# A change to a kernel

A Trainium2 kernel in raw Bass. Each change is traced through the code before it is run; then its result is given, and at the end why.

## The inputs

From the reference program:

~~~python
D_MODEL = 1024
BATCH = 1
SEQ = 256
DEPTH = 1
EPS = 1e-6
CONV_WIDTH = 4
N_BRANCHES = 3
GMLP_WIDTH = D_MODEL
GMLP_GROUPS = 8
GMLP_GROUP_DIM = GMLP_WIDTH // GMLP_GROUPS
GMLP_CHUNK = 128
LRU_WIDTH = D_MODEL
LRU_HEADS = 8
LRU_HEAD_DIM = LRU_WIDTH // LRU_HEADS
LRU_C = 8.0
SSD_WIDTH = D_MODEL
SSD_HEAD_DIM = 64
SSD_HEADS = SSD_WIDTH // SSD_HEAD_DIM
SSD_GROUPS = 4
SSD_HEADS_PER_GROUP = SSD_HEADS // SSD_GROUPS
SSD_STATE = 128
SSD_CHUNK = 128
SSD_CONV_DIM = SSD_WIDTH + 2 * SSD_GROUPS * SSD_STATE
MLP_HIDDEN = 4 * D_MODEL
GMLP_IN = 2 * GMLP_WIDTH
LRU_IN = 2 * LRU_WIDTH
SSD_IN = SSD_WIDTH + SSD_CONV_DIM + SSD_HEADS
GATE_IN = N_BRANCHES * D_MODEL
D_IN = GMLP_IN + LRU_IN + SSD_IN + GATE_IN
SPLIT_POINTS = (GMLP_IN,
                GMLP_IN + LRU_IN,
                GMLP_IN + LRU_IN + SSD_WIDTH,
                GMLP_IN + LRU_IN + SSD_WIDTH + SSD_CONV_DIM,
                GMLP_IN + LRU_IN + SSD_IN)
HEAD_DIM = 64
ATT_HEADS = 8
D_FF = 2816
def setup_inputs(seed=0):
    out = dict(first_inputs(seed))
    for name, value in second_inputs(seed + 1).items():
        if name != "x":
            out[name + "_2"] = value
    return out
def setup_inputs(seed=0):
    import zlib
    import numpy as np
    out = dict(_drawn_inputs(seed))
    spreads = {}
    factors = {'lru_b_r': 8.0,
     'lru_b_i': 6.653,
     'rwkv_w2_2': 2.798,
     'rwkv_k_k_2': 2.768,
     'rwkv_lnx_w_2': 3.679,
     'rwkv_lnx_b_2': 22.2,
     'ffn2_post_g_2': 3.543,
     'attn_out_g_2': 2.824,
     'rwkv_r_k_2': 2.892}
    for name, (base, spread) in spreads.items():
        noise = np.random.default_rng([zlib.crc32(name.encode()), seed]).standard_normal(out[name].shape)
        drawn = base * np.exp(spread * noise) if base else spread * noise
        out[name] = __import__('jax').numpy.asarray(drawn.astype(out[name].dtype))
    for name, factor in factors.items():
        out[name] = (out[name] * factor).astype(out[name].dtype)
    return out
~~~

## The kernel

This version passes the check below. Parts that the changes do not touch are left out, as marked.

~~~python
from contextlib import ExitStack
import numpy as np
import concourse.bass as bass
from concourse import mybir
F32 = mybir.dt.float32
F32R = mybir.dt.float32r
BF16 = mybir.dt.bfloat16
ALU = mybir.AluOpType
ACT = mybir.ActivationFunctionType
AX_X = mybir.AxisListType.X
P = 128
T = 256
# ... lines 13 to 24 left out
ATT_HEADS = 8
HD = 64
AB = 4
RC = 64
NRC = T // RC
# ... lines 30 to 35 left out
for _name, _width in (
# ... lines 37 to 41 left out
    ("rwkv_r_k_2", 4), ("rwkv_lnx_w_2", 4), ("rwkv_lnx_b_2", 4), ("attn_out_g_2", 4),
# ... lines 43 to 63 left out
        self.segs, self.mixed, self.tiles, self.rings, self.before = {}, {}, [], [], []
        self.last, self.turn = {}, 0
# ... lines 66 to 69 left out
        self.last[ring] = len(self.rings)
# ... lines 71 to 78 left out
        self.last, self.turn = {}, 1
# ... lines 80 to 144 left out
    return 4 * p + 2 * sum(q < p for q in RENEWED) + i + 2 * (p in RENEWED and i > 2)
def turned_parts(p, i=0):
    return 4 * p + sum(q < p for q in RENEWED) + i + (p in RENEWED)
def turned_block(k, b):
    at = T * (b % 4 // 2)
    return k.slots[2 * (b // 4) + b % 2][:, at:at + T]
BANK_BY_BANK = (0, 2, 1, 3, 4, 6, 5, 7)
TOKENS = np.r_[RC:3 * RC, 0:RC, 3 * RC:T]
SPARE = 24
HIGHEST = 3e38
def tiles(n):
    return ((i, i % RING, i // RING) for i in range(n))
def at(eng, i, size=1):
    return bass.ds(i * size, size)
class Steps:
    def __init__(self, eng, sem):
        self.eng, self.sem, self.n = eng, sem, 0
    def do(self, ins):
        ins.then_inc(self.sem, 1)
        self.n += 1
    def settle(self, back=0):
        self.eng.wait_ge(self.sem, self.n - back)
SMALL_EVENTS = (
    "x_in x_half first_hi half_lo consts_in late_in lru_w_in step_v step_a sq rms_mm rms_sqrt hi_ready lo_ready tiles_used evacuated "
    "act_out op_ready set_up taps ssd_silu conv_done dt_mm dt_scaled sp_z sp_act dt_made rows_mm rows_made "
    "xs_tr xs_ev b_tr b_ev cb_mm cbm xdec st_mm st_ev rb_mm e_exp ex_exp mt ce y_mm y_ev "
    "yz gn_sq gn_mm gn_sqrt gn_inv gn_wide gn_done "
    "v_mm v_gelu v_mean v_sq v_var v_sqrt v_norm rs_turned gws mix_mm "
    "lru_conv ri_mm ri_sig gated_in lru_at lru_q lru_sqrt "
    "hid_t hid_hi acc_done tok_ev tok_sq tok_sd turned op_hi inv_h inv_wide h_root gains_in x_gained "
    "rope_in att_in masks_in padded us_in lora_in lora_mm lora_sig g_ev kk_norm kd_in "
# ... lines 176 to 182 stand in the diff
    k = Kit()
    k.nc = nc
    def sb(name, shape, dtype=F32):
        return ctx.enter_context(nc.sbuf_tensor(name, shape, dtype))
    raw_at = -(-nc.sbuf_base // 32) * 32
    k.raw = sb("raw_ring", [P, WRING, TILE])
    k.wlo = nc.alloc_sbuf_tensor_at("weight_lo", [P, WRING, TILE], F32R, offset=raw_at)
    k.whi = sb("weight_hi", [P, WRING, TILE], F32R)
    k.x = sb("x_stream", [P, KB, T])
    k.cols = sb("cols", [P, NCOLS])
    k.ones = sb("ones", [P, P])
    k.ident = sb("ident", [P, P])
    k.tri = sb("tri", [P, P])
    k.blk = sb("block_ones", [P, P])
    k.rs = sb("rs", [P, T])
    k.sd = sb("sd", [P, T])
    k.eps = sb("eps", [P, 2])
    k.rv = sb("rv", [P, T])
    k.dt_rows = k.rv
    k.wdt = sb("dt_weight", [P, KB, 16])
    k.wdt_hi = sb("dt_weight_hi", [P, KB, 16], F32R)
    k.wdt_lo = sb("dt_weight_lo", [P, KB, 16], F32R)
    k.pre = sb("pre", [P, RING, T])
    k.small = sb("small", [P, 640])
    k.diag = sb("diagonal", [P, P])
    arena_floats = 22592
    arena_at = -(-nc.sbuf_base // 32) * 32
    k.arena = sb("arena", [P, arena_floats + 6 * KB * T])
    k.operand = {}
    for n, name in enumerate(("A", "B0", "B1")):
        off = arena_at + 4 * (arena_floats + 2 * n * KB * T)
# ... lines 214 to 219 left out
    k.chain_bank, k.y_bank = k.slots[2], k.slots[3]
    k.prob_bank = k.y_bank
# ... lines 222 to 231 left out
    k.before = k.plan.before
# ... lines 233 to 298 left out
    k.gout = region(3072, 4)
# ... lines 300 to 307 left out
    k.bv = region(1024, 4)
    k.by_sine = [region(tail + 10240, 4), k.bv]
# ... lines 310 to 315 left out
    k.cb, k.aq = (k.arena[:, tail + at_:tail + at_ + 4096].rearrange("p (d c b w t) -> p d c b w t", d=2, c=NRC, b=AB, w=2)
# ... lines 317 to 319 left out
    k.att_p = region(tail + 2048, 2, 512)
    k.att_o = region(tail + 3072, NCH, 512)
    k.att_mask = region(22048, 2)
    units = lambda start: region(start, 8, RC)
# ... lines 324 to 328 left out
    k.nt, k.tc, k.uc = ([units(9760 + 1536 * lane + 512 * n) for lane in range(2)] for n in range(3))
# ... lines 330 to 333 left out
    k.ttc = [units(at_) for at_ in (15904, 19488, 7168, 22048)]
    k.xs, k.sa, k.st = units(0), units(512), units(2048)
    k.ysq = k.arena[:, 2560:3072].rearrange("p (c b v) -> p c b v", b=AB, c=2)
    k.ytok = k.pre[:].rearrange("p c (b v) -> p c b v", b=AB)
    k.lora = k.arena[:, tail + 10240:tail + 11776].rearrange("p (w n) -> p w n", w=3)
    return k
def col(k, name, b=0):
    c = COLS[name] + b
    return k.cols[:, c:c + 1]
# ... lines 343 to 391 left out
def sync_program(k, sp, a, out):
# ... lines 393 to 396 left out
    for t, (dram, index, w) in enumerate(k.plan.tiles):
# ... lines 398 to 413 left out
        if in_halves(k, t):
            sp.dma_start(k.raw[0:HD, slot, 0:w], a[dram][index, 0:HD, 0:w]).then_inc(k.landed[slot], 16)
            sp.wait_ge(k.s["sa_mm"], NRC // 2 + 1 + t - k.segs["out_2"].start - WRING)
# ... lines 417 to 420 left out
        cols = slice(512 * half, 512 * half + 512)
        sp.wait_ge(k.s["tok_ev"], stream_parts(FFN2_P, i + 1))
        sp.dma_start(out[:, m, cols], k.x_tok[:, m, cols]).then_inc(k.s["x_in"], 16)
    sp.wait_ge(k.s["x_in"], 96)
def gpsimd_program(k, pool):
    def low_parts(first, last):
        for t in range(first, last):
            slot, w = t % WRING, k.widths[t]
            pool.wait_ge(k.s["hi_ready"], t + 1)
            for part in (slice(0, w // 2), slice(w // 2, w)):
                last = k.nc.gpsimd.tensor_tensor(k.wlo[:, slot, part], k.raw[:, slot, part],
                                                 k.whi[:, slot, part].bitcast(F32), ALU.subtract)
            last.then_inc(k.s["lo_ready"], 1)
    before_rwkv = k.segs["out_2"].start
    pool.wait_ge(k.s["op_ready"], KB)
    low_parts(1, before_rwkv)
    pool.wait_ge(k.s["rope_ev"], 3)
    def first_inverse(j):
        if j >= 2:
            pool.wait_ge(k.s["u_mm"], 10 * (j // 2 - 1) + 9 + j % 2)
        for d in (1, 0):
            rows = slice(HD * d, HD * d + HD)
            pool.wait_ge(k.s["z_ev"], 4 * j + 4 - 2 * d)
            k.nc.gpsimd.tensor_tensor(k.nt[j % 2][rows], k.z4[j][rows, d, :, :, 0, :].rearrange("p h b t -> p (h b) t"),
                                      k.stack[rows].unsqueeze(1).to_broadcast([HD, 8, RC]), ALU.add).then_inc(k.s["nt_in"], 1)
            pool.wait_ge(k.s["nt_in"], 2 * j + 2 - d)
        k.nc.gpsimd.tensor_tensor(k.ttc[j], k.nt[j % 2], k.levels[:, 0:1, :].to_broadcast([P, 8, RC]),
                                  ALU.mult).then_inc(k.s["tt_first"], 1)
        pool.wait_ge(k.s["tt_first"], j + 1)
    first_inverse(0)
    first_inverse(1)
# ... lines 452 to 457 stand in the diff
def block_product(k, ps, slot, op, b, blocks):
    n = slice(b * P, (b + 1) * P)
    mm, w_hi, w_lo = k.nc.tensor.matmul, k.whi[:, slot, n], k.wlo[:, slot, n]
    mm(ps, w_hi, op.hi[:, b, :], start=b == 0, stop=False)
    mm(ps, w_hi, op.lo[:, b, :], start=False, stop=False)
    return mm(ps, w_lo, op.hi[:, b, :], start=False, stop=b == blocks - 1)
TURNED = ("hn_mlp", "hn_ffn1", "hn_mix", "hn_ffn2")
def highs_before(operand):
    return KB * (1 + TURNED.index(operand)) if operand in TURNED else None
def leading(k, pe, t0, n0, op, kt, highs=None):
    pe.wait_ge(k.s["lo_ready"], t0 + LEAD)
    if highs is not None:
        pe.wait_ge(k.s["op_hi"], highs + 1)
        mm, n = k.nc.tensor.matmul, slice(0, P)
        tiles_ = [(k.product[n0 + i][:, 0:T], (t0 + i) % WRING) for i in range(LEAD)]
        for ps, slot in tiles_:
            mm(ps, k.whi[:, slot, n], op.hi[:, 0, :], start=True, stop=False)
            mm(ps, k.wlo[:, slot, n], op.hi[:, 0, :], start=False, stop=False)
        pe.wait_ge(k.s["op_ready"], op.base + 1)
        for ps, slot in tiles_:
            mm(ps, k.whi[:, slot, n], op.lo[:, 0, :], start=False, stop=False)
    for b in range(0 if highs is None else 1, kt):
        pe.wait_ge(k.s["op_ready"], op.base + b + 1)
        for i in range(LEAD):
            last = block_product(k, k.product[n0 + i][:, 0:T], (t0 + i) % WRING, op, b, kt)
            if b == kt - 1:
                last.then_inc(k.s["tiles_used"], 1)
def tile_product(k, pe, t, n, op, kt, first=False):
    pe.wait_ge(k.s["lo_ready"], t + 1)
    if k.before[n] is not None:
        pe.wait_ge(k.s["evacuated"], k.before[n] + 1)
# ... lines 489 to 491 left out
        last = block_product(k, k.product[n][:, 0:T], t % WRING, op, b, kt)
# ... lines 493 to 513 left out
        last = low_product(k, 0, op, ps, b)
# ... lines 515 to 521 left out
        last = low_product(k, t, op, ps, b)
    last.then_inc(k.s["tiles_used"], 1)
def dense(k, pe, name, after=None, ahead=None):
# ... lines 525 to 536 left out
def token_half(x, m, inner_first=False):
    if not inner_first:
        return x[:, m * P:(m + 1) * P]
    return x[:, RC:3 * RC] if m == 0 else x.rearrange("p (c t) -> p c t", c=NRC)[:, 0:4:3, :]
# ... lines 541 to 553 left out
        last = mm(ps, hi, k.wlo[:, slot, cols], start=False, stop=j == n - 1)
# ... lines 555 to 573 left out
        last = turned(1, b, k.x_tok, k.ident, start=b % 4 < 2)
# ... lines 575 to 582 left out
        last = turned(1, b, k.f_tok, k.diag, stop=b % 4 >= 2, copied=False)
# ... lines 584 to 587 left out
        last = k.nc.tensor.matmul(bank, (weights or k.ones)[:], src[:, b, :], start=b == 0, stop=b == blocks - 1)
    return last
def tensor_program(k, pe):
# ... lines 591 to 611 left out
        last = mm(ps, k.wdt_lo[:, b, :], op.hi[:, b, :], start=False, stop=b == KB - 1)
# ... lines 613 to 667 left out
    def ssd_inputs(i):
# ... lines 669 to 675 left out
        elif i == 2:
# ... lines 677 to 679 left out
        elif i == 4:
            x_by_token(2)
            x_by_token(3)
        elif i == 5:
# ... lines 684 to 687 left out
        elif i == 6:
# ... lines 689 to 691 left out
    def rb(n):
        if n == 0:
            pe.wait_ge(s["rows_made"], 1)
        elif n == 1:
# ... lines 696 to 712 left out
    def head_pair(n):
# ... lines 714 to 720 left out
        elif n >= 2:
# ... lines 722 to 767 left out
    def behind_branch_c(i):
# ... lines 769 to 773 left out
        elif i in (3, 5):
# ... lines 775 to 809 left out
    def mixed(name, order, scale_behind=None):
# ... lines 811 to 815 left out
        for kind, j in m.order[LEAD:]:
            t, slot = m.tile[kind, j], m.slot[kind, j]
            if kind == "down":
# ... lines 819 to 822 left out
                elif j == n - 1:
# ... lines 824 to 861 left out
    def behind_qk(i):
# ... lines 863 to 885 left out
        if i == 7:
            pe.wait_ge(s["g_ev"], 1)
# ... lines 888 to 914 left out
    def scores(n):
# ... lines 916 to 918 left out
        else:
            pe.wait_ge(s["vt_ev"], 1)
            pe.wait_ge(s["bonus_ev"], 2)
# ... lines 922 to 928 left out
    def turned_probabilities(h):
        pe.wait_ge(s["s_exp"], h + 1)
        if h:
            pe.wait_ge(s["o_ev"], h)
# ... lines 933 to 939 left out
    def weighted_values(h):
        pe.wait_ge(s["p_ev"], h + 1)
        for it in range(NCH):
            for jt in range(NCH):
                last = mm(k.prob_bank[:, it * 64:it * 64 + 64],
                          k.att_p[:, h % 2, jt * T + it * P:jt * T + (it + 1) * P],
                          k.att_v[:, jt, h * 64:h * 64 + 64], start=jt == 0, stop=jt == NCH - 1)
        last.then_inc(s["o_mm"], 1)
    def attention(p):
        h = p // 2
        if p % 2:
            if 1 <= h <= ATT_HEADS:
                turned_probabilities(h - 1)
        else:
            if h < ATT_HEADS:
# ... lines 955 to 958 left out
            if 2 <= h < ATT_HEADS + 2:
                weighted_values(h - 2)
    def attention_by_feature():
        pe.wait_ge(s["o_fin"], 1)
        pe.wait_ge(s["bc_ev"], 6)
        for b in range(AB):
            chunks = k.turn_bank[b // 2][:, (b % 2) * T:(b % 2 + 1) * T].rearrange("p (c t) -> p c t", c=NRC)
            for ch in range(NCH):
                last = k.nc.tensor.transpose(chunks[:, 1::2, :] if ch else chunks[:, 2::-2, :],
                                             k.att_o[:, ch, b * P:(b + 1) * P], k.ident[:])
        last.then_inc(s["o_tr"], 1)
    half = lambda n: slice(HD * n, HD * n + HD)
    chunk = lambda d, j: NRC - 1 - j if d else j
# ... lines 972 to 1010 left out
    def level_left(j, level):
        pe.wait_ge(s["t_ev"], nth(j, level, 5))
# ... lines 1013 to 1015 left out
        per_unit(LANES[j % 2][1], k.nt[j % 2], k.tc[j % 2]).then_inc(s["u_mm"], 1)
    def level_both(j, level):
        pe.wait_ge(s["u_ev"], nth(j, level, 5))
        if level == 1:
            pe.wait_ge(s["tt_first"], j + 1)
        else:
            pe.wait_ge(s["tt_ev"], nth(j, level - 1, 5))
        per_unit(LANES[j % 2][0], k.uc[j % 2], k.ttc[j]).then_inc(s["tt_mm"], 1)
# ... lines 1024 to 1031 left out
    def from_state(j):
        if j:
            pe.wait_ge(s["ss_ev"], j)
            pe.wait_ge(s["y_taken"], j)
        else:
            pe.wait_ge(s["s_red"], ATT_HEADS)
            pe.wait_ge(s["o_ev"], ATT_HEADS)
        x, y, z, aq, st = k.chain_bank, k.y_bank, k.z4[j], k.aq, k.st
# ... lines 1040 to 1082 left out
    def solve(j):
        pe.wait_ge(s["x_ev"], j + 1)
        pe.wait_ge(s["tt_ev"], nth(j, 5, 5))
        per_unit(k.chain_bank, k.ttc[j], k.xs).then_inc(s["sa_mm"], 1)
    def to_state(j):
        pe.wait_ge(s["sa_ev"], j + 1)
        state, y, z, sa, onward = k.chain_bank, k.y_bank, k.z4[j], k.sa, j + 1 < NRC
# ... lines 1090 to 1122 left out
        last.then_inc(s["yy_mm"], 1)
# ... lines 1124 to 1149 left out
    for level in range(2, 6):
# ... lines 1151 to 1157 left out
        if level == 5:
            pe.wait_ge(s["s_red"], ATT_HEADS)
# ... lines 1160 to 1162 left out
    pe.wait_ge(s["tt_ev"], nth(0, 5, 5))
    chunk_products(2, 0, LANES[0])
    attention(16)
    pe.wait_ge(s["tt_ev"], nth(1, 5, 5))
# ... lines 1167 to 1176 left out
    def half_row(n, parts=slice(0, 2)):
        if n == 0:
            pe.wait_ge(s["tt_ev"], nth(2, 5, 5))
        elif n == 1:
            pe.wait_ge(s["tt_ev"], nth(3, 5, 5))
# ... lines 1182 to 1188 left out
    def feature_major(n):
        pe.wait_ge(s["y_norm"], n + 1)
        for b in range(AB):
            for i, c_ in enumerate(((1, 2), (0, 3))[n]):
                last = by_head(k.slots[n][:, b * P + i * RC:b * P + (i + 1) * RC], k.ytok[:, c_, b, :], k.stack[:])
        last.then_inc(s["y_fm"], 1)
    for level in range(1, 6):
# ... lines 1196 to 1202 left out
        elif level == 3:
            from_state(1)
        elif level == 4:
            solve(1)
            attention_by_feature()
        elif level == 5:
# ... lines 1209 to 1238 left out
    last = seg.n if last is None else last
# ... lines 1240 to 1275 left out
def conv(k, v, steps, piece, bank, src, dst, w, n_blocks, done):
    pair = [(bank[:, j * T:(j + 1) * T], 2 * piece + j) for j in range(2)]
    v.wait_ge(k.s["taps"], done[1] + 1)
    for tap in range(1, 4):
        for part, b in pair:
            if tap > 1:
                steps.settle(1)
            steps.do(k.nc.vector.scalar_tensor_tensor(dst[:, b, :] if tap == 3 else part, src[:, b, tap:tap + T],
                                                      col(k, w, tap * n_blocks + b), part, ALU.mult, ALU.add))
    steps.settle()
    v.sem_inc(k.s[done[0]], 1)
def gated_sum(k, v, steps, gate, first=False):
    def write(i, t, j, q, product):
# ... lines 1289 to 1292 left out
        else:
            steps.do(k.nc.vector.tensor_tensor(product, product, g, ALU.mult))
            steps.settle()
            k.nc.vector.tensor_tensor(m, product, m, ALU.add).then_inc(k.s["evacuated"], 1)
    return write
def merged_sum(k, v, steps, gate):
    op = k.made["merged"]
    v.wait_ge(k.s["tiles_used"], op.free)
    def write(i, t, j, q, product):
# ... lines 1302 to 1304 left out
        steps.do(k.nc.vector.tensor_tensor(product, product, k.m[:, i, :], ALU.add))
        steps.settle()
        by_chunk = lambda x: x.rearrange("p (c t) -> p c t", c=NRC)
# ... lines 1308 to 1319 left out
def vector_program(k, v):
    s, c, nv = k.s, Small(k), k.nc.vector
    st = Steps(v, s["step_v"])
# ... lines 1323 to 1330 left out
    def stream_low(b):
        nv.scalar_tensor_tensor(op.lo[:, b, :], k.x[:, b, :], col(k, "norm_mix_g", b), op.hi[:, b, :].bitcast(F32),
# ... lines 1333 to 1346 left out
    for half, folded in enumerate((k.rv, k.sd)):
        v.wait_ge(s["sq"], 4 * half + 4)
        st.do(nv.tensor_reduce(folded[:], k.sq0[:, 4 * half:4 * half + 4, :].rearrange("p b t -> p t b"), AX_X, ALU.add))
# ... lines 1350 to 1381 left out
    for ch in range(NCH):
        st.do(nv.tensor_tensor(c.z[:, ch * 16:ch * 16 + 16], k.bank[2][:, ch * 16:ch * 16 + 16], c.dtb, ALU.add))
# ... lines 1384 to 1389 left out
    st.do(nv.tensor_scalar(c.u, c.e, 1.0, None, ALU.add))
# ... lines 1391 to 1400 left out
    st.do(nv.tensor_tensor(c.ln, c.ln, c.d, ALU.add))
    st.settle()
    st.do(nv.scalar_tensor_tensor(c.sp, c.z, 0.0, c.ln, ALU.max, ALU.add))
# ... lines 1404 to 1411 left out
    st.do(nv.tensor_tensor(k.adt_pick[:], k.ident[:, 0:16], k.ident[:, 32:48], ALU.add))
# ... lines 1413 to 1418 left out
    st.do(nv.tensor_tensor(c.v_shift, c.v_sum[:, 0:4:2], c.v_sum[:, 1:4:2], ALU.add))
# ... lines 1420 to 1443 left out
    nv.tensor_tensor(c.v_var, c.v_sq[:, 0:4:2], c.v_sq[:, 1:4:2], ALU.add).then_inc(s["v_var"], 1)
# ... lines 1445 to 1457 left out
    def y_out(b):
        v.wait_ge(s["y_mm"], b + 1)
        nv.scalar_tensor_tensor(k.xc[:, b, :], k.xc[:, b, :], col(k, "ssd_d", b), k.bank[2 + b % 2][:, 0:T],
                                ALU.mult, ALU.add).then_inc(s["y_ev"], 1)
# ... lines 1462 to 1481 left out
    def group_norm(half):
        v.wait_ge(s["gn_wide"], 1)
        for b in range(4 * half, 4 * half + 4):
            g = (b // 2) % 2
            st.do(nv.scalar_tensor_tensor(k.z[:, b, :], k.z[:, b, :], col(k, "ssd_norm_g", b),
# ... lines 1487 to 1491 left out
    def normed_values(m):
# ... lines 1493 to 1496 left out
        nv.tensor_scalar(k.v[:, m, :], k.v[:, m, :], c.v_shift[:, m:m + 1], c.v_inv[:, m:m + 1], ALU.add,
# ... lines 1498 to 1510 left out
    def mix_shift(half):
        v.wait_ge(s["gws"], 2)
        for g in range(4 * half, 4 * half + 4):
            st.do(nv.scalar_tensor_tensor(k.bs[:, g, :], k.bank[2 + half][:, (g % 4) * P:(g % 4 + 1) * P],
                                          col(k, "gmlp_ln_b", g), k.bs[:, g, :], ALU.mult, ALU.add))
# ... lines 1516 to 1529 left out
    def mixed_values(n):
# ... lines 1531 to 1533 left out
        for i, g in enumerate((2 * n, 2 * n + 1)):
            st.do(nv.scalar_tensor_tensor(g4[:, i], g4[:, i], col(k, "gmlp_ln_g", g),
                                          k.bs[:, g, :].unsqueeze(1).to_broadcast([P, NCH, P]), ALU.mult, ALU.add))
# ... lines 1537 to 1557 left out
    def lru(half, step):
# ... lines 1559 to 1562 left out
        if step == 0:
            v.wait_ge(s["lru_at"], 3 * half + 3)
            st.do(nv.memset(k.a[:, 4 * half:4 * half + 4, 0:1], 0.0))
            for two, bank in zip(blocks, banks):
                last = nv.scalar_tensor_tensor(bank[:], wide(k.r[:, two, :]), 1.0, bank[:], ALU.add, ALU.mult)
            last.then_inc(s["lru_q"], 1)
        elif step == 1:
# ... lines 1570 to 1573 left out
        elif step == 2:
            for two, bank in zip(blocks, banks):
                st.do(nv.tensor_tensor_scan(bank[:], wide(k.a[:, two, :]), bank[:], 0.0, ALU.mult, ALU.add))
        elif step == 3:
# ... lines 1578 to 1594 left out
    def token_sums(p, dst, start, order, add):
        for i, (m, half) in enumerate(order):
# ... lines 1597 to 1601 left out
            nv.scalar_tensor_tensor(o, ps, add(m), o, ALU.mult, ALU.add).then_inc(s["tok_ev"], 1)
# ... lines 1603 to 1621 left out
    lows_of_turned("hn_mlp", lambda b: col(k, "norm_mlp_g", b))
    def mlp_inverse():
        v.wait_ge(s["tok_sq"], 4)
        st.do(nv.tensor_tensor(c.ms, c.ss[:, 0:4:2], c.ss[:, 1:4:2], ALU.add))
        st.settle()
        st.do(nv.tensor_scalar(c.ms, c.ms, 1.0 / D, EPS, ALU.mult, ALU.add))
# ... lines 1628 to 1678 left out
    def added(m, half):
        cols = slice(512 * half, 512 * half + 512)
        nv.scalar_tensor_tensor(k.x_tok[:, m, cols], k.f_tok[:, m, cols], c.inv[:, m:m + 1],
                                k.x_tok[:, m, cols], ALU.mult, ALU.add).then_inc(s["tok_ev"], 1)
# ... lines 1683 to 1739 left out
    lows_of_turned("hn_mix", lambda b: col(k, "mix_pre_g_2", b))
# ... lines 1741 to 1743 left out
    st.do(nv.tensor_tensor(sm[:, 0:15], k.cols[:, prev_g:prev_g + 15], k.cols[:, next_g:next_g + 15], ALU.add))
    st.settle()
    st.do(nv.tensor_scalar(sm[:, 0:15], sm[:, 0:15], -1.0, 1.0, ALU.mult, ALU.add))
    ka = COLS["rwkv_k_a_2"]
    st.do(nv.tensor_scalar(sm[:, 16:20], k.cols[:, ka:ka + 4], -1.0, 1.0, ALU.mult, ALU.add))
# ... lines 1749 to 1761 left out
    def shifted_sum(i):
        b, part = RWKV_ORDER[i], k.product[first + i][:, T:2 * T]
        v.wait_ge(s["us_in"], i + 1)
        st.do(nv.scalar_tensor_tensor(part, k.upad[:, b, 0:T], col(k, "rwkv_mu_prev_2", b), part, ALU.mult, ALU.add))
        st.settle()
        nv.scalar_tensor_tensor(k.us[:, b, :], k.upad[:, b, 2:2 + T], col(k, "rwkv_mu_next_2", b), part,
                                ALU.mult, ALU.add).then_inc(s["evacuated"], 1)
    wide = lambda x: x.rearrange("p b t -> p (b t)")
    def decay_scan(d):
# ... lines 1771 to 1776 left out
        st.do(nv.tensor_tensor_scan(o, k.reset, x, 0.0, ALU.mult, ALU.add))
# ... lines 1778 to 1800 left out
    by_chunk = lambda x: x.rearrange("p b (c t) -> p b c t", c=NRC)
# ... lines 1802 to 1817 left out
    def bonus():
        st.settle()
        st.do(nv.tensor_tensor(k.bonus[:], k.kd[:, 0:4, :], k.kd[:, 4:8, :], ALU.add))
# ... lines 1821 to 1825 left out
    def bonus_values():
        v.wait_ge(s["bonus_mm"], 1)
        v.wait_ge(s["k_swap"], 64)
        for n in range(2):
            nv.tensor_tensor(k.bv[:, 2 * n:2 * n + 2, :], k.bank[2 + n][:].rearrange("p (b t) -> p b t", b=2),
                             k.us[:, 8 + 2 * n:10 + 2 * n, :], ALU.mult).then_inc(s["bonus_ev"], 1)
# ... lines 1832 to 1863 left out
    def rope(what, first, n):
# ... lines 1865 to 1868 left out
        nv.tensor_tensor(x, x, k.swapped[what][:, blocks, :], ALU.add).then_inc(s["rope_ev"], 1)
# ... lines 1870 to 1872 left out
    for i, b in enumerate(RWKV_ORDER):
# ... lines 1874 to 1881 left out
        elif i == 11:
            decay_scan(1)
        elif i == 13:
# ... lines 1885 to 1887 left out
    for i in range(12):
# ... lines 1889 to 1894 left out
        elif i == 2:
# ... lines 1896 to 1900 left out
        elif i == 3:
            bonus()
        elif i == 5:
            kk_applied()
            kk_and_a()
        elif i == 7:
            decayed_keys()
            decayed_queries()
        elif i == 9:
            rope(0, 0, 4)
            rope(1, 0, 2)
            bonus_values()
            grown_keys(1)
    rope(1, 2, 2)
    v.wait_ge(s["att_in"], 16)
    def attention_scores(h):
        v.wait_ge(s["s_mm"], h + 1)
        if h >= 2:
            v.wait_ge(s["p_tr"], h - 1)
        for it in range(NCH):
            row = slice(it * T, it * T + T)
            last = nv.tensor_tensor_reduce(k.att_s[:, h % 2, row], k.score_banks[h % 2][:, row], k.att_mask[:, it, :],
                                           -(HD ** -0.5), HIGHEST, ALU.add, ALU.min,
                                           sm[:, 80 + 2 * h + it:81 + 2 * h + it])
        last.then_inc(s["s_red"], 1)
    def attention_out(h):
        v.wait_ge(s["s_exp"], h + 1)
        den = sm[:, 112 + 2 * h:114 + 2 * h]
        st.do(nv.reciprocal(den, sm[:, 96 + 2 * h:98 + 2 * h]))
        v.wait_ge(s["o_mm"], h + 1)
        st.settle()
        nv.tensor_tensor(k.att_o[:, :, h * 64:(h + 1) * 64], k.prob_bank[:, 0:P].rearrange("p (i q) -> p i q", i=2),
                         den.unsqueeze(2).to_broadcast([P, 2, 64]), ALU.mult).then_inc(s["o_ev"], 1)
    def attention(p):
        h = p // 2
        if h < ATT_HEADS:
            attention_scores(h)
# ... lines 1938 to 1949 stand in the diff
        st.do(nv.reciprocal(sm[:, 160:176], sm[:, 144:160]))
        st.settle()
        o = k.att_o.rearrange("p a (h q) -> p (a h) q", h=8)
        nv.tensor_tensor(o, o, sm[:, 160:176].unsqueeze(2).to_broadcast([P, 16, 64]), ALU.mult).then_inc(s["o_fin"], 1)
    def attention_lows():
        op = k.made["y_mix"]
        for b in range(AB):
            v.wait_ge(s["y_att_ev"], 2 * (b // 2) + 2)
            nv.scalar_tensor_tensor(op.lo[:, b, :], k.turn_bank[b // 2][:, (b % 2) * T:(b % 2 + 1) * T],
                                    col(k, "attn_out_g_2", b), op.hi[:, b, :].bitcast(F32), ALU.mult,
                                    ALU.subtract).then_inc(s["op_ready"], 1)
    units = lambda bank: bank[:].rearrange("p (u t) -> p u t", u=8)
    by_way = lambda x: x.rearrange("p (d b) t -> p d b t", d=2)
    LANES = [(k.bank[0], k.bank[1]), (k.bank[3], k.slots[0])]
    SPARE_BANKS = (k.bank[2], k.slots[1])
    flat = lambda x: x.rearrange("p u t -> p (u t)")
    def chunk_products(j, d, banks):
        v.wait_ge(s["aq_mm"], 2 * j + 2 - d)
        for h in range(2):
            nv.tensor_tensor(k.z4[j][:, d, h].rearrange("p b w t -> p b (w t)"), banks[h][:].rearrange("p (b n) -> p b n", b=AB),
                             k.edges[:, d:d + 1, :].to_broadcast([P, AB, P]), ALU.mult).then_inc(s["z_ev"], 1)
    def first_turned(j):
        v.wait_ge(s["tt_first"], j + 1)
        nv.transpose(flat(k.tc[j % 2]), flat(k.ttc[j])).then_inc(s["t_ev"], 1)
    def nth(j, level, levels):
        return 2 * levels * (j // 2) + 2 * (level - 1) + j % 2 + 1
    def level_left(j, level):
        v.wait_ge(s["u_mm"], nth(j, level, 5))
        nv.tensor_tensor(k.uc[j % 2], units(LANES[j % 2][1]), k.levels[:, level:level + 1, :].to_broadcast([P, 8, RC]),
                         ALU.mult).then_inc(s["u_ev"], 1)
    def turned(j, level):
        v.wait_ge(s["tt_mm"], nth(j, level, 5))
        nv.transpose(flat(k.tc[j % 2]), LANES[j % 2][0][:]).then_inc(s["t_ev"], 1)
    def new_state(j):
        v.wait_ge(s["ss_mm"], j + 1)
        w = wt[:, :, j].unsqueeze(2).to_broadcast([P, 8, RC])
        if j:
            st.do(nv.tensor_tensor(k.st, units(k.chain_bank), k.st, ALU.add))
            st.settle()
            nv.tensor_tensor(k.st, k.st, w, ALU.mult).then_inc(s["ss_ev"], 1)
        else:
# ... lines 1991 to 2003 stand in the diff
                                for c1 in range(256 + 32 * n, 288 + 32 * n, 8))
        wide4 = lambda x: x.unsqueeze(3).to_broadcast([P, 2, AB, RC])
        st.settle()
        if stage == 0:
            st.do(nv.tensor_reduce(mean, y, AX_X, ALU.add))
            st.settle()
            st.do(nv.tensor_scalar(mean, mean, 1.0 / HD, None, ALU.mult))
        elif stage == 1:
            if n:
                nv.tensor_tensor(y, y, wide4(mean), ALU.subtract).then_inc(s["y_sq"], 1)
            else:
                st.do(nv.tensor_tensor(y, y, wide4(mean), ALU.subtract))
                st.settle()
                st.do(nv.tensor_tensor(k.ysq, y, y, ALU.mult))
        elif stage == 2:
            if n:
                v.wait_ge(s["y_sqrt"], 2)
            nv.tensor_reduce(var, k.ysq, AX_X, ALU.add).then_inc(s["y_sq"], 1)
        else:
            v.wait_ge(s["y_sqrt"], 3 if n else 1)
# ... lines 2024 to 2039 stand in the diff
    to_operand = lambda x, n, b: x[:, 4 + b:6 + b, n * P:(n + 1) * P].rearrange("p b (c t) -> p b c t", c=2)
    def rwkv_values(n, b):
# ... lines 2042 to 2047 stand in the diff
    def rwkv_lows(n, b):
        op = k.made["y_mix"]
        if n == 0:
            v.wait_ge(s["y_hi"], b // 2 + 1)
        else:
            v.wait_ge(s["y_mixed"], 3 + b // 2)
            st.do(nv.tensor_copy(to_operand(op.hi, n, b), from_slot(n, b)))
            st.settle()
        last = nv.tensor_tensor(to_operand(op.lo, n, b), from_slot(n, b), to_operand(op.hi, n, b).bitcast(F32), ALU.subtract)
        last.then_inc(s["op_ready"] if n else s["y_inner"], 2)
    attention(0)
    attention(2)
    v.wait_ge(s["masks_in"], 32)
    chunk_products(0, 1, LANES[0])
    chunk_products(0, 0, LANES[1])
    chunk_products(1, 1, SPARE_BANKS)
    chunk_products(1, 0, LANES[0])
    attention_out(0)
    first_turned(0)
    level_left(0, 1)
    attention_scores(2)
    first_turned(1)
    attention(6)
    level_left(1, 1)
    turned(0, 1)
    turned(1, 1)
    for level in range(2, 6):
        level_left(0, level)
        level_left(1, level)
        attention(4 + 2 * level)
        if level < 5:
            turned(0, level)
            turned(1, level)
    chunk_products(2, 1, SPARE_BANKS)
    chunk_products(2, 0, LANES[0])
    attention(16)
    chunk_products(3, 1, LANES[1])
    first_turned(2)
    chunk_products(3, 0, SPARE_BANKS)
    attention(18)
    for level in range(1, 6):
        level_left(2, level)
        if level == 1:
            first_turned(3)
# ... lines 2092 to 2112 stand in the diff
    for stage in range(4):
        y_norm(0, stage)
    rwkv_values(0, 0)
    outputs(3)
    v.wait_ge(s["y_taken"], 4)
    y_norm(1, 0)
    rwkv_lows(0, 0)
    y_norm(1, 1)
    rwkv_values(0, 2)
    y_norm(1, 2)
    y_norm(1, 3)
    rwkv_lows(0, 2)
    for b in (0, 2):
        rwkv_values(1, b)
        rwkv_lows(1, b)
    v.wait_ge(s["gains_in"], 32)
    renew(MIX_P, k.gain_rows[2])
    lows_of_turned("hn_ffn2", lambda b: col(k, "ffn2_pre_g_2", b))
    renewed(MIX_P)
    stream_root()
    scale_row()
    ffn("ffn2")
    renew(FFN2_P, k.gain_rows[3])
def high_part(k, act, t):
    t += WRING - 1
    if t < k.total:
        slot, w = t % WRING, k.widths[t]
        act.wait_ge(k.landed[slot], landings(k, t))
        k.nc.scalar.activation(k.whi[:, slot, 0:w], k.raw[:, slot, 0:w], ACT.Copy).then_inc(k.s["hi_ready"], 1)
def scalar_segment(k, act, name, work=None, first=0, last=None):
    seg = k.segs[name]
    last = seg.n if last is None else last
# ... lines 2145 to 2161 left out
def scalar_program(k, act, a):
    s, c, na = k.s, Small(k), k.nc.scalar
    st = Steps(act, s["step_a"])
# ... lines 2165 to 2169 left out
    def stream_high(b):
        f(op.hi[:, b, :], k.x[:, b, :], ACT.Copy, scale=col(k, "norm_mix_g", b)).then_inc(s["op_hi"], 1)
    def square(b):
        f(k.sq0[:, b, :], k.x[:, b, :], ACT.Square).then_inc(s["sq"], 1)
    def first_high(t):
        act.wait_ge(k.landed[t], 16)
        f(k.whi[:, t, :], k.raw[:, t, :], ACT.Copy).then_inc(s["hi_ready"], 1)
# ... lines 2177 to 2181 left out
    f(k.whi[:, 0, 0:512], k.raw[:, 0, 0:512], ACT.Copy).then_inc(s["first_hi"], 1)
    f(k.whi[:, 0, 512:1024], k.raw[:, 0, 512:1024], ACT.Copy).then_inc(s["hi_ready"], 1)
# ... lines 2184 to 2196 left out
    def first_taps(p):
# ... lines 2198 to 2200 left out
        for j in range(2):
            b = 2 * p + j
            last = f(k.conv_bank[p % 3][:, j * T:(j + 1) * T], k.xbc_pad[:, b, 0:T], ACT.Identity,
                     bias=col(k, "ssd_conv_b", b), scale=col(k, "ssd_conv_w", b))
# ... lines 2205 to 2231 left out
    def v_square(i):
# ... lines 2233 to 2236 left out
        f(k.v_junk[:, i % 2, :], k.v[:, m, half * 512:half * 512 + 512], ACT.Square, bias=c.v_shift[:, m:m + 1],
# ... lines 2238 to 2260 left out
    f(k.bt, k.bank[2][:], ACT.Copy).then_inc(s["b_ev"], 1)
# ... lines 2262 to 2280 left out
    for half in range(2):
        act.wait_ge(s["st_mm"], half + 1)
        f(k.state[:, half * 512:half * 512 + 512], k.bank[(1, 2)[half]][:], ACT.Copy).then_inc(s["st_ev"], 1)
# ... lines 2284 to 2286 left out
    for g in range(GROUPS):
        act.wait_ge(s["yz"], 2 * g + 2)
        f(k.gn_sq[:, 2 * g:2 * g + 2, :], k.z[:, 2 * g:2 * g + 2, :], ACT.Square).then_inc(s["gn_sq"], 1)
# ... lines 2290 to 2303 left out
    def lru_taps(n):
# ... lines 2305 to 2307 left out
        for j in range(2):
            b = 2 * n + j
            last = f(k.bank[n % 2][:, j * T:(j + 1) * T], k.xb_pad[:, b, 0:T], ACT.Identity,
                     bias=col(k, "lru_conv_b", b), scale=col(k, "lru_conv_w", b))
# ... lines 2312 to 2322 left out
    for b in range(KB):
# ... lines 2324 to 2327 left out
        f(k.r[:, b, :], k.bank[2 + b % 2][:, 0:T], ACT.Sigmoid, bias=col(k, "lru_b_r", b)).then_inc(s["ri_sig"], 1)
        i = k.bank[2 + b % 2][:, T:512]
        f(i, i, ACT.Sigmoid, bias=col(k, "lru_b_i", b)).then_inc(s["ri_sig"], 1)
    def lru_decay(half):
# ... lines 2332 to 2343 left out
        f(k.r[:, h4, :], k.a[:, h4, :], ACT.Square).then_inc(s["lru_at"], 1)
# ... lines 2345 to 2364 left out
    def row_squares(x, total):
        if squared[0] >= 4:
            act.wait_ge(s["tok_sq"], squared[0] - 3)
        f(k.junk[:, squared[0] % 4, :], x, ACT.Square, accum_out=total).then_inc(s["tok_sq"], 1)
# ... lines 2369 to 2394 left out
    def highs_of_turned(p, name, gain, late):
        op = k.made[name]
        act.wait_ge(s["tiles_used"], op.free)
        for b in range(KB):
# ... lines 2399 to 2402 left out
            f(op.hi[:, b, :], turned_block(k, b), ACT.Copy,
# ... lines 2404 to 2406 left out
    def high_of_hidden(m, j):
# ... lines 2408 to 2410 left out
        f(op.hi[:, j % KB, :], k.hid[:, j % KB, :], ACT.Copy).then_inc(s["hid_hi"], 1)
    highs_of_turned(OUT_P, "hn_mlp", lambda b: col(k, "norm_mlp_g", b),
# ... lines 2413 to 2446 left out
    def whole_row(x, total, n):
        act.wait_ge(s["tok_sq"], squared[0])
        f(k.junk[:, 2 * n:2 * n + 2, :].rearrange("p a b -> p (a b)"), x, ACT.Square, accum_out=total).then_inc(s["tok_sq"], 1)
# ... lines 2450 to 2464 left out
    def ffn(kind):
        m = k.mixed[kind]
        act.wait_ge(s["tiles_used"], k.made[m.hidden].free)
        for kind_, j in m.order:
# ... lines 2469 to 2476 left out
            elif kind_ == "up" and j == FF2 - 1:
# ... lines 2478 to 2487 left out
    highs_of_turned(FFN1_P, "hn_mix", lambda b: col(k, "mix_pre_g_2", b), lambda: last_high_part(k.mixed["ffn1"], 0))
# ... lines 2489 to 2495 left out
    def shift_first(i):
        b = RWKV_ORDER[i]
        act.wait_ge(s["padded"], i + 1)
        f(k.product[first + i][:, T:2 * T], k.upad[:, b, 1:T + 1], ACT.Copy, scale=sm[:, b:b + 1]).then_inc(s["us_in"], 1)
    def sigmoids(dst, made, bias):
        act.wait_ge(s["lora_mm"], made)
        for n in range(8):
            f(dst[:, n, :], k.bank[n // 2][:, (n % 2) * T:(n % 2 + 1) * T], ACT.Sigmoid,
              bias=col(k, bias, n)).then_inc(s["lora_sig"], 1)
    rate = float(np.exp(-0.5))
    wt = sm[:, 176:208].rearrange("p (u j) -> p u j", u=8)
    for i in range(15):
# ... lines 2508 to 2512 left out
        elif i == 5:
            shifted(3)
            f(k.us[:, 14, :], k.us[:, 14, :], ACT.Sigmoid).then_inc(s["lora_in"], 1)
        elif i == 7:
            sigmoids(k.lw, 1, "rwkv_w0_2")
        elif i == 9:
            shifted(7)
            for b in range(AB):
                last = f(k.kk_sq[:, b, :], k.us[:, 4 + b, :], ACT.Square, scale=col(k, "rwkv_k_k_2", b))
            last.then_inc(s["kk_norm"], 1)
        elif i == 10:
            for b in range(AB):
                last = f(k.kk[:, b, :], k.us[:, 4 + b, :], ACT.Copy, scale=col(k, "rwkv_k_k_2", b))
        elif i == 11:
            sigmoids(k.ia, 2, "rwkv_a0_2")
        elif i == 13:
            act.wait_ge(s["lora_sig"], 16)
            for d in range(2):
                for b in range(AB):
                    last = f(k.kd[:, 4 * d + b, :], k.ia[:, 4 * d + b, :], ACT.Identity, bias=sm[:, 16 + b:17 + b],
                             scale=col(k, "rwkv_k_a_2", b))
                last.then_inc(s["kd_in"], 1)
    for i in range(12):
        if i < 8:
            scalar_segment(k, act, "qk", None, i, i + 1)
        elif i < 10:
            scalar_segment(k, act, "att_v", None, i - 8, i - 7)
        if i == 0:
# ... lines 2541 to 2543 left out
            for b in range(AB):
                last = f(k.turned[:, b, :], k.us[:, b, :], ACT.Copy, scale=sm[:, 20 + b:21 + b])
            last.then_inc(s["r_scaled"], 1)
        elif i == 1:
# ... lines 2548 to 2550 left out
        elif i == 2:
            act.wait_ge(s["kk_norm"], 5)
            f(k.kk_wide.rearrange("p n (h q) -> p (n h) q", q=HD),
              sm[:, 240:256].unsqueeze(2).to_broadcast([P, 16, HD]), ACT.Copy).then_inc(s["kk_norm"], 1)
            shifted(15)
            act.dma_start(k.masks, a["rwkv_masks"]).then_inc(s["masks_in"], 16)
        elif i == 3:
            act.wait_ge(s["lora_mm"], 3)
            for n in range(2):
                last = f(k.gout[:, 2 * n:2 * n + 2, :], k.bank[2 + n][:].rearrange("p (b t) -> p b t", b=2), ACT.Copy)
            last.then_inc(s["g_ev"], 1)
        elif i == 4:
            act.wait_ge(s["decay_exp"], 1)
            f(k.lc, k.lc, ACT.Exp, scale=-rate).then_inc(s["decay_exp"], 1)
            act.wait_ge(s["decay_exp"], 3)
            for d, at_end in ((0, RC - 1), (1, 0)):
                ends = k.lc[:, 4 * d:4 * d + 4, :].rearrange("p b (c t) -> p b c t", c=NRC)[:, :, :, at_end]
                f(wt[:, 4 * d:4 * d + 4, :], ends[:, :, ::-1] if d else ends, ACT.Copy).then_inc(s["wt_made"], 1)
    values = k.segs["att_v"]
    act.wait_ge(s["rs_turned"], 3)
    for m in range(NCH):
        if m == 0:
            act.wait_ge(s["vt_mm"], 1)
        else:
            act.wait_ge(s["tiles_used"], values.start + 4)
        f(k.att_v[:, m, :], k.value_bank[m][:], ACT.Copy, scale=c.rs_col[:, m:m + 1]).then_inc(s["vt_ev"], 1)
        if m == 0:
            scalar_segment(k, act, "att_v", None, 2, 3)
    scalar_segment(k, act, "att_v", None, 3, 4)
    def attention_exp(h):
        act.wait_ge(s["s_red"], h + 1)
        for it in range(NCH):
            x = k.att_s[:, h % 2, it * T:(it + 1) * T]
            last = f(x, x, ACT.Exp, bias=sm[:, 80 + 2 * h + it:81 + 2 * h + it], scale=-1.0,
                     accum_out=sm[:, 96 + 2 * h + it:97 + 2 * h + it])
        last.then_inc(s["s_exp"], 1)
    def probabilities(h):
        act.wait_ge(s["p_tr"], h + 1)
        if h >= 2:
            act.wait_ge(s["o_mm"], h - 1)
        f(k.att_p[:, h % 2, :], k.prob_bank[:], ACT.Copy).then_inc(s["p_ev"], 1)
    def attention(p):
        h = p // 2
        if p % 2:
            if 1 <= h <= ATT_HEADS:
# ... lines 2596 to 2601 stand in the diff
    def attention_highs():
        op = k.made["y_mix"]
        act.wait_ge(s["o_tr"], 1)
        for b in range(AB):
            f(op.hi[:, b, :], k.turn_bank[b // 2][:, (b % 2) * T:(b % 2 + 1) * T], ACT.Copy,
              scale=col(k, "attn_out_g_2", b)).then_inc(s["y_att_ev"], 1)
    def y_root(n):
        c0 = 256 + 32 * n
        act.wait_ge(s["y_sq"], 3 if n else 1)
        f(sm[:, c0 + 16:c0 + 24], sm[:, c0 + 8:c0 + 16], ACT.Sqrt, bias=k.eps[:, 1:2],
          scale=1.0 / HD).then_inc(s["y_sqrt"], 1)
    def outer_squares():
        act.wait_ge(s["y_sq"], 2)
        f(k.ysq, k.ytok[:, 0:4:3], ACT.Square).then_inc(s["y_sqrt"], 1)
    units = lambda bank: bank[:].rearrange("p (u t) -> p u t", u=8)
    def inverse(j, level):
        act.wait_ge(s["tt_mm"], 10 * (j // 2) + 2 * (level - 1) + j % 2 + 1)
        if level < 5:
            act.wait_ge(s["t_ev"], 10 * (j // 2) + 2 * level + j % 2 + 1)
        f(k.ttc[j], units((k.bank[0], k.bank[3])[j % 2]), ACT.Copy).then_inc(s["tt_ev"], 1)
    def keys_by_token(j, banks):
        act.wait_ge(s["bc_mm"], j + 1)
        for d in range(2):
            f(k.tok[j][:, d].rearrange("p b h n -> p (b h n)"), banks[d][:], ACT.Copy).then_inc(s["bc_ev"], 1)
    def values_window(n):
        act.wait_ge(s["v_tok_mm"], n + 1)
        f(k.vtok[n].rearrange("p b h v -> p (b h v)"), k.slots[1][:], ACT.Copy).then_inc(s["v_tok_ev"], 1)
    def output_highs(b):
        hi = k.made["y_mix"].hi
        act.wait_ge(s["y_mixed"], b // 2 + 1)
        f(hi[:, 4 + b:6 + b, 0:P], k.slots[0][:, b * P:(b + 2) * P].rearrange("p (b t) -> p b t", b=2),
          ACT.Copy).then_inc(s["y_hi"], 1)
    def right_side(j):
        act.wait_ge(s["x_mm"], j + 1)
        f(k.xs, units(k.chain_bank), ACT.Copy).then_inc(s["x_ev"], 1)
    def solution(j):
        act.wait_ge(s["sa_mm"], j + 1)
        f(k.sa, units(k.chain_bank), ACT.Copy).then_inc(s["sa_ev"], 1)
    attention(0)
    attention(2)
    attention(3)
    keys_by_token(0, (k.bank[3], k.slots[0]))
    keys_by_token(1, (k.bank[2], k.slots[1]))
    attention(5)
    attention(4)
    attention(6)
    inverse(0, 1)
    values_window(0)
    attention(7)
    inverse(1, 1)
    for level in range(2, 6):
        attention(4 + 2 * level)
        if level < 5:
            values_window(level - 1)
        inverse(0, level)
        attention(5 + 2 * level)
        inverse(1, level)
    attention(17)
    right_side(0)
    keys_by_token(2, (k.bank[2], k.slots[1]))
    ahead = {1: lambda: solution(0), 3: lambda: right_side(1), 4: lambda: solution(1)}
    behind = {2: attention_root, 4: attention_highs}
# ... lines 2664 to 2673 stand in the diff
    scalar_segment(k, act, "out_2", None, 1, 2)
    right_side(3)
    y_root(0)
    solution(3)
    output_highs(0)
    scalar_segment(k, act, "out_2", None, 2, 3)
    act.wait_ge(s["y_taken"], 2)
    act.dma_start(k.arena[:, 12336:12336 + 2 * D], a["gain_rows"][:, 2 * D:4 * D]).then_inc(s["gains_in"], 16)
    outer_squares()
    output_highs(2)
    y_root(1)
    scalar_segment(k, act, "out_2", None, 3, KB - AFTER)
    sums_norm(MIX_P, k.segs["out_2"].start + KB, 1.0, k.eps[:, 0:1])
    highs_of_turned(MIX_P, "hn_ffn2", lambda b: col(k, "ffn2_pre_g_2", b),
                    lambda: scalar_segment(k, act, "out_2", None, KB - AFTER, KB - AFTER + 1))
    scalar_segment(k, act, "out_2", None, KB - AFTER + 1, KB - AFTER + 2)
    stream_norm(MIX_P)
    scalar_segment(k, act, "out_2", None, KB - AFTER + 2, KB)
    ffn("ffn2")
    sums_norm(FFN2_P, end_of("ffn2"), 4.0, c.eps4)
def second_constants():
    p, t = np.arange(P), np.arange(T)
    half = HD // 2
    inv = (np.float32(10000.0) ** (-np.arange(0, HD, 2, dtype=np.float32) / np.float32(HD))).astype(np.float32)
    ang = (t.astype(np.float32)[None, :] * inv[p % half][:, None]).astype(np.float32)
    sign = np.where(p % HD < half, 1.0, -1.0).astype(np.float32)[:, None]
    i, j = t[:, None], t[None, :]
    count = sum(((i - j) % d == 0) & (np.abs(i - j) <= w // 2) for w, d in ((128, 1), (512, 4), (2048, 16)))
    logs = np.where(count > 0, np.log(np.maximum(count, 1)), -1e30).astype(np.float32)
    s, r = np.arange(RC)[:, None], np.arange(RC)[None, :]
    edges, levels = [], []
    for d in range(2):
        before = (s < r) if d == 0 else (s > r)
# ... lines 2707 to 2802 left out
~~~

## The check

Each version is built for the chip and then run in the instruction-level simulator with its race detector on. The run must end, and the outputs must be finite and agree with the reference within bounds. A version can fail by a data race, a semaphore race, a deadlock, NaN or inf, wrong values, a read of memory that it has not written, or a refusal by the build. The simulator fills memory that was never written with NaN and refuses most reads of bytes that still belong to an earlier tile.

## Change 1, to the kernel above

~~~diff
--- before.py
+++ after.py
@@ -176,7 +176,7 @@
     "l_ex decay_exp r_scaled wt_made bonus_in bonus_mm q_swap k_swap rope_ev "
     "vt_mm vt_ev s_mm s_red s_exp p_tr p_ev o_mm o_ev o_sq o_sqrt o_fin o_tr "
     "v_tok_mm v_tok_ev cb_made cbaq_made y_att_ev y_mixed y_hi aq_mm z_ev nt_in bc_mm bc_ev half_mm "
-    "tt_first u_mm u_ev t_ev tt_mm tt_ev bonus_ev y_taken "
+    "tt_first u_mm u_ev t_ev tt_mm tt_ev bonus_ev y_taken gains_made o_squares "
     "x_mm x_ev sa_mm sa_ev yy_mm ss_mm ss_ev y_sq y_sqrt y_norm y_fm y_inner"
 ).split()
 def allocate(nc, ctx):
@@ -452,6 +452,18 @@
     ahead = before_rwkv + 5
     low_parts(before_rwkv, ahead)
     pool.wait_ge(k.s["lo_ready"], ahead)
+    pool.wait_ge(k.s["g_ev"], 1)
+    pool.wait_ge(k.s["bonus_ev"], 2)
+    for b in range(AB):
+        last = k.nc.gpsimd.tensor_scalar(k.bv[:, b, :], k.bv[:, b, :], col(k, "rwkv_lnx_b_2", b), None, ALU.add)
+    last.then_inc(k.s["gains_made"], 1)
+    pool.wait_ge(k.s["gains_made"], 1)
+    k.nc.gpsimd.tensor_tensor(k.bv, k.bv, k.gout, ALU.mult).then_inc(k.s["gains_made"], 1)
+    pool.wait_ge(k.s["gains_made"], 2)
+    for b in range(AB):
+        last = k.nc.gpsimd.tensor_scalar(k.gout[:, b, :], k.gout[:, b, :], col(k, "rwkv_lnx_w_2", b), None, ALU.mult)
+    last.then_inc(k.s["gains_made"], 1)
+    pool.wait_ge(k.s["gains_made"], 3)
     first_inverse(2)
     first_inverse(3)
     low_parts(ahead, k.total)
@@ -1938,12 +1950,8 @@
         if 2 <= h < ATT_HEADS + 2:
             attention_out(h - 2)
     squares = k.att_p.rearrange("p a b -> p (a b)")
-    def attention_squares():
-        v.wait_ge(s["o_ev"], ATT_HEADS)
-        flat = k.att_o.rearrange("p a b -> p (a b)")
-        st.do(nv.tensor_tensor(squares, flat, flat, ALU.mult))
     def attention_sums():
-        st.settle()
+        v.wait_ge(s["o_squares"], 1)
         nv.tensor_reduce(sm[:, 128:144], squares.rearrange("p (g q) -> p g q", q=64), AX_X, ALU.add).then_inc(s["o_sq"], 1)
     def attention_norm():
         v.wait_ge(s["o_sqrt"], 1)
@@ -1991,13 +1999,9 @@
             nv.tensor_tensor(k.st, units(k.chain_bank), w, ALU.mult).then_inc(s["ss_ev"], 1)
     def outputs(j):
         v.wait_ge(s["yy_mm"], j + 1)
-        y = by_way(units(k.y_bank))
-        o = (k.ytok[:, 0:4:3], k.ytok[:, 1:3], k.ytok[:, 2:0:-1], k.ytok[:, 3::-3])[j]
-        if j < NRC // 2:
-            nv.tensor_copy(o, y).then_inc(s["y_taken"], 1)
-        else:
-            v.wait_ge(s["y_taken"], NRC // 2)
-            nv.tensor_tensor(o, y, o, ALU.add).then_inc(s["y_taken"], 1)
+        o = (k.ytok[:, 2:0:-1], k.ytok[:, 3::-3])[j - NRC // 2]
+        v.wait_ge(s["y_taken"], NRC // 2)
+        nv.tensor_tensor(o, by_way(units(k.y_bank)), o, ALU.add).then_inc(s["y_taken"], 1)
     def y_norm(n, stage):
         y = (k.ytok[:, 1:3], k.ytok[:, 0:4:3])[n]
         mean, var, root, inv = (sm[:, c1:c1 + 8].rearrange("p (c b) -> p c b", c=2)
@@ -2024,16 +2028,6 @@
             st.do(nv.reciprocal(inv, root))
             st.settle()
             nv.tensor_tensor(y, y, wide4(inv), ALU.mult).then_inc(s["y_norm"], 1)
-    def gains():
-        v.wait_ge(s["g_ev"], 1)
-        v.wait_ge(s["bonus_ev"], 2)
-        for b in range(AB):
-            st.do(nv.scalar_tensor_tensor(k.bv[:, b, :], k.bv[:, b, :], col(k, "rwkv_lnx_b_2", b), k.gout[:, b, :],
-                                          ALU.add, ALU.mult))
-        st.settle()
-        for b in range(AB):
-            st.do(nv.tensor_scalar(k.gout[:, b, :], k.gout[:, b, :], col(k, "rwkv_lnx_w_2", b), None, ALU.mult))
-        st.settle()
     mine = lambda n, x: (x[:, :, RC:3 * RC].rearrange("p b (c t) -> p b c t", c=2) if n == 0 else
                          x.rearrange("p b (c t) -> p b c t", c=NRC)[:, :, 0:4:3, :])
     from_slot = lambda n, b: k.slots[n][:, b * P:(b + 2) * P].rearrange("p (b c t) -> p b c t", b=2, c=2)
@@ -2042,6 +2036,7 @@
         two, y = slice(b, b + 2), from_slot(n, b)
         if b == 0:
             v.wait_ge(s["y_fm"], n + 1)
+            v.wait_ge(s["gains_made"], 3)
         st.do(nv.tensor_tensor(y, y, mine(n, k.gout[:, two, :]), ALU.mult))
         st.settle()
         nv.tensor_tensor(y, y, mine(n, k.bv[:, two, :]), ALU.add).then_inc(s["y_mixed"], 1)
@@ -2092,21 +2087,16 @@
         level_left(3, level)
         if level == 2:
             new_state(0)
-            outputs(0)
         elif level == 5:
             attention_lows()
             new_state(1)
-            outputs(1)
         if level < 5:
             turned(2, level)
             turned(3, level)
-        if level == 1:
-            attention_squares()
-        elif level == 2:
+        if level == 2:
             attention_sums()
         elif level == 3:
             attention_norm()
-    gains()
     new_state(2)
     outputs(2)
     v.wait_ge(s["y_taken"], 3)
@@ -2596,6 +2586,13 @@
                 probabilities(h - 1)
         elif h < ATT_HEADS:
             attention_exp(h)
+    def attention_squares():
+        act.wait_ge(s["o_ev"], ATT_HEADS)
+        f(k.att_p.rearrange("p a b -> p (a b)"), k.att_o.rearrange("p a b -> p (a b)"), ACT.Square).then_inc(s["o_squares"], 1)
+    def outputs(j):
+        act.wait_ge(s["yy_mm"], j + 1)
+        f((k.ytok[:, 0:4:3], k.ytok[:, 1:3])[j], k.y_bank[:].rearrange("p (d b t) -> p d b t", d=2, b=AB),
+          ACT.Copy).then_inc(s["y_taken"], 1)
     def attention_root():
         act.wait_ge(s["o_sq"], 1)
         f(sm[:, 144:160], sm[:, 128:144], ACT.Sqrt, bias=k.eps[:, 0:1], scale=1.0 / HD).then_inc(s["o_sqrt"], 1)
@@ -2664,10 +2661,15 @@
     for level in range(1, 6):
         if level in ahead:
             ahead[level]()
+        if level == 2:
+            outputs(0)
         inverse(2, level)
         inverse(3, level)
+        if level == 1:
+            attention_squares()
         if level in behind:
             behind[level]()
+    outputs(1)
     scalar_segment(k, act, "out_2", None, 0, 1)
     right_side(2)
     solution(2)
~~~

### Trace

**1. Hunks.**
- Events: `gains_made` and `o_squares` are added.
- Pool: after `low_parts(before_rwkv, ahead)`, `k.bv` and `k.gout` are updated in place, with three `gains_made` increments.
- Vector: `attention_squares` goes, and `attention_sums` waits on `o_squares` instead of `st.settle()`.
- Vector: `outputs` keeps only j = 2, 3, and `gains` goes. `rwkv_values` waits `gains_made` 3, and the calls to `outputs(0)`, `outputs(1)` and `gains()` go.
- Scalar: `attention_squares` writes `att_p`. `outputs(0)` and `outputs(1)` copy `y_bank` to `ytok` with `y_taken`. The calls stand at level 1, at level 2 and after the loop.

**2. Pool arithmetic.** The old form was `(bv + lnx_b) * gout`, then `gout * lnx_w`. The new form is bv += b, bv *= gout, gout *= w, so the values agree. All operands are in SBUF, and the Trainium skill bars GpSimd only from PSUM. `k.bv` spans floats 1024–2047 and `k.gout` 3072–4095. Each pass writes in place on the same partitions, so no core needs another core's output.

**3. Pool ordering.** Do the middle passes see the earlier ones complete? Each pass increments on its last block, and a wait for 1, 2, 3 follows. Each Q7 core takes its share in order, and the skill says completion requires all eight cores, so the last block's increment covers blocks 0–2. The multiply reads `gout` before wait 2, and only after it does `gout` change. Writers of the inputs: `gout` by the scalar copy under `g_ev`, `bv` by `bonus_values` under `bonus_ev` 2; both are waited for. `cols` is read by vector and scalar work leading to these events (`col(k, "rwkv_k_k_2", b)` and others). The load's own lines are left out.

**4. Is the early update harmful to another user of these bytes?** `by_sine[1]` is `k.bv`. `bonus_values` waits `k_swap` 64 before overwriting it, so the swap DMAs have ended by `bonus_ev`. The later `xs` (0–511), `sa` (512–1023), `st` (2048–2559) and `ysq` (2560–3071) miss both regions. The first consumer, `rwkv_values(0, 0)`, now waits `gains_made` 3; later calls follow in vector order. Both awaited events come from the projection phase, before the attention work, so pool cannot be waiting on itself.

**5. Squares.** Vector's `attention_out(7)`, in `attention(18)`, gives `o_ev` 8 before the level loop. Scalar waits for 8 at the end of level 1. `att_p` was last read by `weighted_values(7)`; `o_mm` 8 precedes `o_ev` 8, so overwriting is safe. Source and destination both flatten to [128, 1024]. The vector sum waits `o_squares` 1, and `attention_norm` changes `att_o` only after `o_sq` and `o_sqrt`, thus after scalar's read. The lost settle covered the square itself; the last earlier reciprocal was already settled in `attention_out`.

**6. Shapes in `outputs`.** `ytok[:, 0:4:3]` is [P, 2, 4, 64], and `y_bank` rearranged as `p d b t` is [P, 2, 4, 64]. Chunks for j = 0 are 0 and 3, for j = 1 they are 1 and 2. Vector index `[j - NRC // 2]` gives `2:0:-1` for j = 2 and `3::-3` for j = 3, the same views as before.

**7. `y_taken` counts.** Scalar gives 1 and 2 in order. Vector's `outputs(2)` waits 2 and makes 3, then `outputs(3)` makes 4. Can an increment of vector satisfy a wait meant for scalar's? Vector adds nothing before seeing 2, so each count has one meaning. PE's `from_state(j)` waits `y_taken` ≥ j before rewriting the bank, which protects scalar's PSUM reads at j = 0 and 1. `y_norm(0)` waits 3 and `y_norm(1)` waits 4, covering scalar's writes of chunks 1, 2 and 0, 3.

**8. Deadlock at level 2?** Scalar waits `yy_mm` 1 before `inverse(2, 2)`. Formerly vector waited `yy_mm` 1 in `outputs(0)` before `turned(2, 2)`, and `inverse(2, 2)` waits `t_ev` 10 + 4 + 0 + 1 = 15, which that transpose supplies. So `yy_mm` 1 never needed `inverse(2, 2)`. Its need of `sa_ev` 1 is met by `solution(0)` at level 1. The squares ahead of it wait only on `o_ev` 8, and vector's `attention_sums` at level 2 needs only level 1 of scalar. No cycle appears.

**9. Deadlock after the loop?** `outputs(1)` waits `yy_mm` 2, which needs `sa_ev` 2 from `solution(1)` at level 4. It follows `inverse(3, 5)`, so it holds back neither inverse. What comes after it is `out_2` segment 0 and `right_side(2)`; the latter needs `from_state(2)`, which needs `y_taken` 2. The exact place of `to_state(1)` on PE is left out; the printed order has `solve(1)` at level 4.

**10. Scalar's `act.wait_ge(s["y_taken"], 2)` before the gains DMA is now met by its own increments.** Does that lose ordering against vector? The target is floats 12336–14383, which overlaps `uc[1]` (12320–12831). Its last write, `level_left(3, 5)`, and its PE read both precede `inverse(3, 5)` through `tt_mm`. Also `solution(3)` stands before the DMA: it needs `from_state(3)`, which waits `ss_ev` 3 and `y_taken` 3. Vector has therefore passed `outputs(2)`, later than the old wait proved. That wait was replaced by a stronger chain.

**11. Removed `gains()` on vector.** Its `g_ev` and `bonus_ev` waits move to pool. Its settles guarded only its own writes; `new_state(2)` settles its own sum.

**12. Forecast.** No fault was found. The riskiest new access is scalar's read of `y_bank` while PE advances, closed by `pe.wait_ge(s["y_taken"], j)`. The remaining doubt is PE and `k.pre` lines left out. The version is expected to pass.

Verdict before the run: it passes the check (chance of passing: 87 in 100).

### Result

The version passed the check. It also gave the right result on a Trainium2 chip.

## Why change 1 passed

A near version deadlocked:

~~~text
DeadlockException: Deadlock detected!
simulate(): machine quiescent with 65 timeline(s) still parked — deadlock:
  core 0 I-13412: parked on SemWait { wait: SyncWait { sync_type: semaphore, id: 241, ant_name: Some("y_taken"), wait_mode: sem_ge_imm, wait_value: Some(1), wait_reg: None }, receive_overhead_ns: 29 }
  core 0 I-1648: parked on SemWait { wait: SyncWait { sync_type: semaphore, id: 118, ant_name: Some("hi_ready"), wait_mode: sem_ge_imm, wait_value: Some(275), wait_reg: None }, receive_overhead_ns: 35 }
[cut]
~~~

From that version to this one:

~~~diff
--- before.py
+++ after.py
@@ -2662,7 +2662,7 @@
         if level in ahead:
             ahead[level]()
+        if level == 2:
+            outputs(0)
         inverse(2, level)
-        if level == 3:
-            outputs(0)
         inverse(3, level)
         if level == 1:
~~~

The placement of `outputs(0)` in the scalar queue could most easily have broken. On PE, `from_state(1)` runs `pe.wait_ge(s["y_taken"], j)` with j = 1, and scalar alone now supplies that first increment. At level 3 scalar starts with `3: lambda: right_side(1)`, which waits `x_mm` 2, the product of `from_state(1)`. So `outputs(0)` must precede level 3's `ahead` entry. `if level == 2: outputs(0)` puts it there. Its own wait, `yy_mm` 1, can be met by then: `solution(0)` ran at level 1, and in the earlier kernel vector waited `yy_mm` 1 before `turned(2, 2)`, which `inverse(2, 2)` needs.

The near version had `outputs(0)` at level 3, after `inverse(2, level)`, hence behind `right_side(1)`. Scalar waits for PE, and PE waits for scalar. The message's I-13412, parked on `y_taken` at value 1, is PE's wait. I-1648, parked on `hi_ready` 275, is likely Pool's `low_parts`, starved because scalar's `out_2` segments come after the loop; the list is cut. In the kernel before the change vector issued `outputs(0)` at its level 2, a queue that `right_side(1)` does not hold up.

The deciding rule, that a wait at the head of a queue holds everything behind it, fits the code and message; the Trainium skill's page "PSUM — Partial Sum Buffer" calls the scalar queue strict FIFO.

The trace in hindsight. The forecast was right. Steps 7 and 8 decided it: recounted, `inverse(2, 2)` needs `t_ev` 10 + 4 + 0 + 1 = 15, and `turned(2, 2)` supplies the fifteenth. Step 8 proved that `outputs(0)` can start at level 2, but never followed its increment onward to `right_side(1)` at level 3, the dependency that the near version broke; step 9 made that forward check only for `outputs(1)` and `right_side(2)`. Step 9 left open where `to_state(1)` stands on PE, and step 12 the left-out PE and `k.pre` lines. The pass settles those doubts for the simulator, and the right chip result agrees.

To carry over. When work that signals another engine moves to a different queue, check both that its own wait can be met at its new place and that no earlier instruction on that queue needs the increment it gives.
